# A change to a kernel

A Trainium2 kernel in raw Bass. Each change is traced through the code before it is run; then its result is given, and at the end why.

## The inputs

From the reference program:

~~~python
D_MODEL = 2048
BATCH = 1
SEQ = 512
DEPTH = 1
D_MIX = D_MODEL
NSA_HEADS = 8
NSA_KV_HEADS = 2
NSA_GROUP = NSA_HEADS // NSA_KV_HEADS
NSA_HEAD_DIM = 128
NSA_WIDTH = NSA_HEADS * NSA_HEAD_DIM
NSA_KV_WIDTH = NSA_KV_HEADS * NSA_HEAD_DIM
CMP_BLOCK = 32
CMP_STRIDE = 16
SLC_BLOCK = 64
SLC_TOP_N = 16
WINDOW = 512
SLC_QBLK = 64
WIN_QBLK = 128
RWKV_WIDTH = D_MIX - NSA_WIDTH
RWKV_HEAD_DIM = 64
RWKV_HEADS = RWKV_WIDTH // RWKV_HEAD_DIM
DECAY_LORA = 64
AAA_LORA = 64
SHIFT_COLS = 3 * RWKV_WIDTH + DECAY_LORA + AAA_LORA
NUM_BUCKETS = 32
MAX_DISTANCE = 1024
NORM_EPS = 1e-6
RWKV_GN_EPS = 64e-5
COL_Q = NSA_WIDTH
COL_KV = 6 * NSA_KV_WIDTH
COL_GATE = 3 * NSA_HEADS
COL_ZA = NSA_WIDTH
COL_ZB = RWKV_WIDTH
IN_COLS = COL_Q + COL_KV + COL_GATE + COL_ZA + SHIFT_COLS + COL_ZB
DEPTH_2 = 2
CHUNK = 64
Q_BLOCK = 128
N_MIXERS = 2
EPS = 1e-6
A_HEADS = 16
A_NOPE = 128
A_ROPE = 64
A_QK = A_NOPE + A_ROPE
A_V = 128
A_Q_LORA = 512
A_KV_LORA = 512
A_WIDTH = A_HEADS * A_V
def setup_inputs(seed=0):
    out = dict(first_inputs(seed))
    for name, value in second_inputs(seed + 1).items():
        if name != "x":
            out[name + "_2"] = value
    return out
def setup_inputs(seed=0):
    import zlib
    import numpy as np
    out = dict(_drawn_inputs(seed))
    spreads = {}
    factors = {'cmp_pos_k': 8.0,
     'rwkv_ln_b': 3.672,
     'a_norm_2': 8.0,
     'a_q_norm_2': 8.0,
     'a_kv_norm_2': 8.0,
     'a_q_gain_2': 8.0,
     'a_k_gain_2': 8.0,
     'b_norm_2': 4.89,
     'b_q_gain_2': 8.0,
     'b_k_gain_2': 8.0,
     'b_lambda_q2_2': 36.07,
     'b_lambda_k2_2': 9.693,
     'b_subln_2': 178.058,
     'b_lambda_q1_2': 2.824,
     'b_lambda_k1_2': 5.071}
    for name, (base, spread) in spreads.items():
        noise = np.random.default_rng([zlib.crc32(name.encode()), seed]).standard_normal(out[name].shape)
        drawn = base * np.exp(spread * noise) if base else spread * noise
        out[name] = __import__('jax').numpy.asarray(drawn.astype(out[name].dtype))
    for name, factor in factors.items():
        out[name] = (out[name] * factor).astype(out[name].dtype)
    return out
~~~

## The kernel

This version passes the check below. Parts that the changes do not touch are left out, as marked.

~~~python
from contextlib import ExitStack, contextmanager
import numpy as np
import concourse.bass as bass
from concourse import mybir
F32 = mybir.dt.float32
F32R = mybir.dt.float32r
I32 = mybir.dt.int32
ALU = mybir.AluOpType
ACT = mybir.ActivationFunctionType
AX = mybir.AxisListType.X
P = 128
T = 512
TB = T // P
# ... lines 14 to 18 left out
NH, NKV, HD = 8, 2, 128
# ... lines 20 to 27 left out
NBUCKET, MAXDIST = 32, 1024
# ... lines 29 to 33 left out
AH, AV = 16, 128
# ... lines 35 to 49 left out
    at, out = 0, {}
# ... lines 51 to 54 left out
def constants():
# ... lines 56 to 59 left out
        at, w = cols[name]
# ... lines 61 to 90 left out
    half = NBUCKET // 2
    large = half + (np.log(nf / np.float32(half)) / np.float32(np.log(MAXDIST / half)) * np.float32(half)).astype(np.int32)
    b = np.where(nd < half, nd, np.minimum(large, NBUCKET - 1))
# ... lines 94 to 103 left out
        at = base
# ... lines 105 to 124 left out
class Kernel:
    def __init__(self, nc, ctx, dram):
# ... lines 127 to 129 left out
        at = [aligned(nc)]
# ... lines 131 to 134 left out
        self.XL = self.sb("XL", [P, KT, T], F32R)
        self.RESR = nc.alloc_sbuf_tensor_at("RESR", [P, KT, T], F32R, offset=at[0])
        self.XHF = nc.alloc_sbuf_tensor_at("XHF", [P, KT, T], F32, offset=at[1])
        self.XLF = nc.alloc_sbuf_tensor_at("XLF", [P, KT, T], F32, offset=at[2])
        self.XHT, self.XLT = ([x[:, c, :] for c in range(KT)] for x in (self.XH, self.XL))
# ... lines 140 to 142 left out
        self.CR = nc.alloc_sbuf_tensor_at("CR", [P, 3, T], F32R, offset=at[3] + 4 * cc["bones"][0])
        self.PRM = self.sb("PRM", [P, 2 * P])
        at.append(aligned(nc))
        self.STG = self.sb("STG", [P, 2, T])
        self.STGR = nc.alloc_sbuf_tensor_at("STGR", [P, 2, T], F32R, offset=at[4])
        at = aligned(nc)
# ... lines 149 to 154 stand in the diff
        self.ONESR = self.sb("ONESR", [P, P], F32R)
        self.PSB = [ctx.enter_context(nc.psum_tensor(f"PS{i}", [P, T], F32)) for i in range(8)]
        self.PROJ = nc.dram_tensor("proj_scratch", [NPROJ, P, T], F32).ap()
        self.RESD = nc.dram_tensor("residual_scratch", [KT, P, T], F32).ap()
# ... lines 159 to 202 left out
        at, n = self.cc[name]
# ... lines 204 to 207 left out
        at, out = 0, []
# ... lines 209 to 215 left out
def f32(ap):
    return ap.bitcast(F32)
# ... lines 218 to 224 left out
        at = 0
# ... lines 226 to 243 left out
def start(k, st, res_out):
# ... lines 245 to 269 left out
    with k.block() as block:
# ... lines 271 to 342 left out
        def _(act):
            A = nc.scalar.activation
            def to_high(c):
                act.wait_ge(turned, c + 1)
                A(k.XH[:, c, :], TURN[c % 4][:, :], ACT.Copy, scale=k.prm("pre_g", c)).then_inc(high, 1)
            def copy(c):
                act.wait_ge(low, c + 1)
                A(k.RES[:, c, :], TURN[c % 4][:, :], ACT.Copy).then_inc(a_copied, 1)
# ... lines 351 to 370 left out
        def _(dve):
# ... lines 372 to 377 left out
            def to_low(c):
                dve.wait_ge(high, c + 1)
                V.scalar_tensor_tensor(out=k.XL[:, c, :], in0=TURN[c % 4][:, :], scalar=k.prm("pre_g", c), in1=f32(k.XH[:, c, :]), op0=ALU.mult, op1=ALU.subtract).then_inc(low, 1)
# ... lines 381 to 398 left out
class Stream:
# ... lines 400 to 427 left out
        at = 0
# ... lines 429 to 431 left out
    def split_high(self, act, n):
# ... lines 433 to 437 left out
        self.nc.scalar.activation(self.shaped(self.high, n), self.shaped(self.raw, n), ACT.Copy).then_inc(self.s_high, 1)
    def split_low(self, dve, n):
# ... lines 440 to 442 left out
        self.nc.vector.tensor_tensor(self.shaped(self.low, n), self.shaped(self.raw, n), f32(self.shaped(self.high, n)), ALU.subtract).then_inc(self.s_low, 1)
# ... lines 444 to 447 left out
        mm = self.nc.tensor.matmul
# ... lines 449 to 459 left out
        mm = self.nc.tensor.matmul
# ... lines 461 to 474 left out
        mm = self.nc.tensor.matmul
# ... lines 476 to 485 left out
        mm = self.nc.tensor.matmul
# ... lines 487 to 513 left out
    for half in (0, 8):
# ... lines 515 to 517 left out
        for half in (0, 8):
# ... lines 519 to 522 left out
        self.at = [0, 0, at]
# ... lines 524 to 539 left out
def nsa(k, st, tiles, ntile, res_out):
# ... lines 541 to 544 left out
    PTS = room.tiles(2 * TB)
    PT = [PTS[:, br * TB:(br + 1) * TB, :] for br in range(2)]
    W1 = PTS.rearrange("p a t -> p (a t)").rearrange("p (l e) -> p l e", e=P)
    VTF = room.take(4 * TB * HD)
    VT = VTF.rearrange("p (r g b d) -> p r g b d", r=2, g=NKV, b=TB)
    FB = VTF[:, 0:T + P]
# ... lines 551 to 558 left out
        at = l // STRIDE
# ... lines 560 to 572 left out
    NI, HG = 3 * TB, NH // NKV
# ... lines 574 to 587 left out
    ev_out = [k.sem(f"nsa_stored{j}") for j in range(2)]
# ... lines 589 to 606 left out
    with k.block() as block:
        @block.sync
        def _(sp):
# ... lines 610 to 617 left out
            def bias_row():
                sp.wait_ge(fb_c, 2)
                sp.dma_start(k.FBIAS, FB[0:NH, :]).then_inc(fb_out, 16)
# ... lines 621 to 625 left out
            def store(t):
                sp.wait_ge(evac_d, t + 1)
                j = features.index(t) % 2
                sp.dma_start(k.PROJ[tiles[t][1], :, :], EV[:, j, :]).then_inc(ev_out[j], 16)
# ... lines 630 to 651 left out
            def pair_inputs():
                sp.wait_ge(s_b, NI * 5)
                pair, low_rank, wa = first_pair_inputs(k)
                for c in (R0, K0, V0, WA0):
                    m = features.index(where[c])
                    sp.wait_ge(ev_out[m % 2], 16 * (m // 2) + 16)
# ... lines 658 to 672 left out
            for j in range(2):
                sp.wait_ge(ev_out[j], 16 * len(features[j::2]))
# ... lines 675 to 684 left out
        def _(pe):
# ... lines 686 to 754 left out
            def values(v):
                h, br = divmod(v, 3)
                O, g = B[4 + h % 2], h // HG
# ... lines 758 to 792 left out
        def _(act):
# ... lines 794 to 810 left out
            def copy(n):
# ... lines 812 to 815 left out
                if br == 2:
                    w = wid(n)
                    A(PTC[0:w, tb * P:(tb + 1) * P], B[2 + n % 2][0:w, 0:P], ACT.Copy).then_inc(s_pt, 1)
                else:
                    A(PT[br][:, 0:tb + 1, tb * P:(tb + 1) * P], B[2 + n % 2][:, 0:(tb + 1) * P].rearrange("p (b t) -> p b t", t=P), ACT.Copy).then_inc(s_pt, 1)
            def high(h):
# ... lines 822 to 824 left out
                A(r32(HL[:, 0, :]), TM, ACT.Copy).then_inc(s_xh, 1)
            act.wait_ge(z0, 4)
            for n, name in enumerate(("pos_k", "pos_v")):
                A(phases(KV[n][:, 2, :])[:, 0:CMP // STRIDE, :], by_phase(k.PRM[:, PC[name]:PC[name] + CMP]), ACT.Copy).then_inc(pos_c, 1)
# ... lines 829 to 854 left out
        def _(dve):
            V = nc.vector
            TTn, STT, TS = V.tensor_tensor, V.scalar_tensor_tensor, V.tensor_scalar
            def evac(t):
# ... lines 859 to 878 left out
                elif kind == "feature":
                    m = features.index(t)
                    if m >= 2:
                        dve.wait_ge(ev_out[m % 2], 16 * (m // 2))
# ... lines 883 to 903 left out
            def bias_rows():
                dve.wait_ge(fb_mm, 2)
                V.tensor_copy(FB[0:NH, 0:T], B[0][0:NH, :]).then_inc(fb_c, 1)
                V.tensor_copy(FB[0:NH, T:T + P], B[1][0:NH, 0:P]).then_inc(fb_c, 1)
# ... lines 908 to 927 left out
            def turned_values(n):
# ... lines 929 to 932 left out
                else:
                    V.tensor_copy(VT[:, n // 2, n % 2, :, :], src).then_inc(v_c, 1)
# ... lines 935 to 967 left out
            def low(h):
                dve.wait_ge(s_xh, h + 1)
                TTn(r32(HL[:, 1, :]), TM, HL[:, 0, :], ALU.subtract).then_inc(s_xl, 1)
# ... lines 971 to 1004 left out
class Marks:
    def __init__(self, k, tag, **order):
        self.order = {e: {n: j + 1 for j, n in enumerate(names)} for e, names in order.items()}
        self.sem = {e: k.sem(f"{tag}_{e}") for e in order}
        self.n = {e: len(names) for e, names in order.items()}
        self.next = dict.fromkeys(order, 0)
    def wait(self, eng, i, *steps):
        for s in steps if i >= 0 else ():
            e, name = s.split(".")
            eng.wait_ge(self.sem[e], i * self.n[e] + self.order[e][name])
    def did(self, instruction, e, name):
        assert self.order[e][name] == self.next[e] % self.n[e] + 1, (e, name, self.next[e] % self.n[e])
        self.next[e] += 1
        instruction.then_inc(self.sem[e], 1)
def rwkv(k, st, tiles, first, OU):
# ... lines 1020 to 1052 left out
    NL = len(LEVELS)
# ... lines 1054 to 1056 left out
    heads, halves, levels = range(2), range(2), range(1, NL)
    A_, B_, K_, V_ = 1, 2, 3, 4
# ... lines 1059 to 1100 left out
    def blk(b):
        return slice(b * P, (b + 1) * P)
# ... lines 1103 to 1114 left out
    with k.block() as block:
# ... lines 1116 to 1643 left out
        def _(dve):
# ... lines 1645 to 1648 left out
            TTn(M[:, 0, :], WA[:, 0:T], WA[:, 1:T + 1], ALU.subtract).then_inc(w_m, 1)
# ... lines 1650 to 1912 left out
class Angles:
# ... lines 1914 to 1944 left out
    def turns(self, dve, shift):
        V, ANG, KF, KI = self.k.nc.vector, self.ANG, self.KF, self.KI
        TWO_PI = float(2 * np.pi)
        c1 = 6.28125
        c2 = float(np.float32(np.floor((TWO_PI - c1) * 2 ** 21) / 2 ** 21))
        c3 = float(TWO_PI - c1 - c2)
# ... lines 1951 to 1954 left out
        for c in (c1, c2, c3):
# ... lines 1956 to 1958 left out
    def wrap(self, dve, out):
        V, ANG, KF = self.k.nc.vector, self.ANG, self.KF
        TWO_PI = float(2 * np.pi)
# ... lines 1962 to 1975 left out
def mixed_out(k, st, OU, angles, YL):
    nc = k.nc
    Y = k.AR[:, 8 * T:24 * T].rearrange("p (c t) -> p c t", t=T)
    SQ, ACC = k.STG, k.AR[:, 30 * T:31 * T]
# ... lines 1980 to 1989 left out
    with k.block() as block:
# ... lines 1991 to 2021 left out
        def _(act):
            nc.scalar.activation(k.XH[:, KT - 1, :], YL, ACT.Copy).then_inc(m_hi, 1)
# ... lines 2024 to 2052 left out
        def _(dve):
            nc.vector.memset(EPSC, EPS).then_inc(m_eps, 1)
            dve.wait_ge(m_hi, 1)
            nc.vector.tensor_tensor(k.XL[:, KT - 1, :], YL, f32(k.XH[:, KT - 1, :]), ALU.subtract).then_inc(m_lo, 1)
# ... lines 2057 to 2083 left out
def latent_units(st, w, wq, wkv, w_out):
# ... lines 2085 to 2091 left out
    NP = AH // 2
# ... lines 2093 to 2106 left out
    for i in range(1, NP):
# ... lines 2108 to 2112 left out
    VU[NP - 1] = kv_unit(NP - 1, P)
# ... lines 2114 to 2116 left out
def latent(k, st, units, res_out):
    nc, d = k.nc, k.d
    B, C = k.PSB, k.c
    heads, steps, halves = range(2), range(TB), range(2)
    NP = AH // 2
# ... lines 2122 to 2130 left out
    KNH, KNL, QNH = ([k.EXTR[:, 2 * n + j, :] for j in halves] for n in range(3))
    QRH = k.EXTR[:, 6, :]
    QNL = [k.ARR[:, j, :] for j in halves]
    QRL, KRH, KRL = (k.ARR[:, n, :] for n in (2, 3, 4))
    take(5 * T)
    KF, KRF, QRF, SGT = tiles(2), take(T), take(T), tiles(2)
    take(T)
    SQ, SWS = tiles(3), take(T)
    XA, XB = (x[:, 0:8, :] for x in (k.XHF, k.XLF))
    S_ = XA[:, 0:4, :].rearrange("p (j e) t -> p j e t", j=2)
    Z = [XA[:, 4:6, :], XA[:, 6:8, :]]
# ... lines 2142 to 2147 stand in the diff
    DM, COS, SIN = k.angles()
    RAW = k.AR[:, 8 * T:16 * T].rearrange("p (a t) -> p a t", t=T)
    GT, SG, RN = k.STG, (SGT[:, 0, :], SGT[:, 1, :]), SWS
    Y = k.AR[:, 8 * T:24 * T].rearrange("p (c t) -> p c t", t=T)
    FIRST = [B[2], B[3], B[5], B[6]]
    CH_, CL = ([k.RESR[:, 8 * x + c, :] for c in range(8)] for x in halves)
    XO = {1: (k.XHT[8:], k.XLT[8:]), 0: (CH_, CL)}
    RT = [COS, SIN] + [DM[:, b, :] for b in range(TB)]
    SQO, ACC = k.STG, KPR
    NHI = [k.XHT[c] for c in range(8)] + [k.XLT[c] for c in range(8)]
    NLO = [k.ARR[:, c, :] for c in range(KT)]
    SB, TBK, OB, FB, MB = B[0:2], B[2:4], B[4], B[5:7], B[7]
    OBK = (MB, FB[0], FB[1])
    TURNED, COLS = (MB, SB[0]), KPR[:, 0:TB * KT]
    AU, KU, QRU, QNU, VU, OU = units
    AT = 25
    UT = KU[1]
    N = Marks(k, "mlap",
              pe=["k0", "k1", "kt0", "kt1", "rk0", "rk1", "qr", "qn0", "qn1", "qns"],
              act=["sk0", "sk1", "rootk", "kh0", "kh1", "krh", "sqr", "sq0", "sq1", "rootq"],
# ... lines 2168 to 2176 stand in the diff
        st.by[QNU[i]] = lambda eng, i=i: N.wait(eng, i, "pe.qn1")
        st.by[VU[i]] = lambda eng, i=i: V_.wait(eng, i, "pe.b")
    O = Marks(k, "mlao", pe=["v0", "v1"], dve=["o0", "o1", "lo"], act=["hi"])
    kp_q, kp_s, kp_m, kp_c, gk = (k.sem("kpe_" + x) for x in ("square", "step", "mul", "sums", "gains"))
    a_evac, a_sig, a_sq, a_sum, a_col, a_mean, a_root, a_rec, a_spread, a_norm, a_hi, a_lo = (k.sem("lat_" + x) for x in (
        "evacuated", "sigmoid", "squares", "summed", "columns", "mean", "root", "recip", "spread", "normed", "hi", "lo"))
    ev_out = [k.sem(f"lat_stored{j}") for j in halves]
# ... lines 2184 to 2188 left out
    def bank_of(t):
        return FIRST[t] if t < 4 else TBK[t % 2]
    z_in = [k.sem(f"mla_gate_in{j}") for j in halves]
# ... lines 2192 to 2196 left out
    def blk(b):
        return slice(b * P, (b + 1) * P)
    def half(j):
        return slice(j * 2 * P, (j + 1) * 2 * P)
    def slot(i):
        return 8 + 2 * i if i < 4 else 2 * (i - 4)
    def spilled(i):
        return 4 <= i < NP - 2
    NSPILL = NP - 6
    with k.block() as block:
        @block.sync
        def _(sp):
            def gate_store(g):
                sp.wait_ge(a_gate, g + 1)
                sp.dma_start(k.PROJ[AG0 + g, :, :], GT[:, g % 2, :]).then_inc(ev_out[g % 2], 16)
            def gates(i):
                if i >= 2:
                    O.wait(sp, i - 2, "dve.lo")
# ... lines 2215 to 2218 left out
                for j in halves:
                    sp.wait_ge(ev_out[j], 16 * i + 16)
                sp.dma_start(Z[i % 2], k.PROJ[AG0 + 2 * i:AG0 + 2 * i + 2, :, :].rearrange("c p t -> p c t")).then_inc(z_in[i % 2], 16)
            def spill(i):
                O.wait(sp, i, "dve.lo")
                for x, buf in enumerate((HI, Z[i % 2])):
                    sp.dma_start(k.MIXD[x][slot(i):slot(i) + 2, :, :].rearrange("c p t -> p c t"), buf).then_inc(o_spill, 16)
            def back():
                V_.wait(sp, NP - 1, "pe.b")
                sp.wait_ge(o_spill, 32 * NSPILL)
                for x in halves:
                    sp.dma_start(f32(k.RESR[:, 8 * x:8 * x + 2 * NSPILL, :]), k.MIXD[x][0:2 * NSPILL, :, :].rearrange("c p t -> p c t")).then_inc(x_back, 16)
            def residual(n):
# ... lines 2232 to 2234 left out
                elif n == 2:
                    S.wait(sp, NP - 1, "dve.b31")
# ... lines 2237 to 2245 left out
            for t in range(2, AT):
                for h in halves:
# ... lines 2248 to 2255 left out
            gate_store(2 * NP - 1)
            gates(0)
            for i in range(NP):
# ... lines 2259 to 2262 left out
                if i + 1 < NP:
                    gates(i + 1)
                st.load(sp, UT + 4 * i + 6)
                if i == NP - 1:
# ... lines 2267 to 2270 left out
            for n in range(KT):
                for m in halves:
                    if UT + 4 * NP + 4 + 2 * n + m < OU[KT - 1, 0] + 5:
                        st.load(sp, UT + 4 * NP + 4 + 2 * n + m)
# ... lines 2275 to 2280 left out
        def _(pe):
            mm = nc.tensor.matmul
            ident = C("ident")
            def key(i, e):
# ... lines 2285 to 2289 left out
                N.did(st.features(pe, KU[i], FB[e][:, :], e * P, CH_, CL, 4), "pe", f"k{e}")
            def sums(src, at, n=1):
                for tb in steps:
                    last = mm(MB[:, at + tb * n:at + (tb + 1) * n], src[:, blk(tb)], C("cmask") if n == 2 else C("ones", 0, 1), start=True, stop=True)
                return last
            def keys_turned(i, e):
# ... lines 2296 to 2300 left out
                    if i == 0:
                        pe.wait_ge(kp_c, 1)
                for tb in steps:
                    last = nc.tensor.transpose(MB[:, blk(tb)], KF[:, e, blk(tb)], ident)
                N.did(last, "pe", f"kt{e}")
# ... lines 2306 to 2312 stand in the diff
            def rotary(i):
                N.wait(pe, i, "dve.kr0")
                N.did(st.features(pe, QRU[i], FB[0][:, :], 0, CH_, CL, 0), "pe", "qr")
            def query(i, e):
                if e:
# ... lines 2318 to 2320 left out
                N.did(st.features(pe, QNU[i], FB[1 - e][:, :], e * P, CH_, CL, 0), "pe", f"qn{e}")
# ... lines 2322 to 2326 left out
            def value(i, j):
                if i + 1 < NP:
# ... lines 2329 to 2331 left out
                V_.did(st.tokens(pe, VU[i], FB[j], (2 * j, 2 * j + 1), CH_, CL, 4), "pe", "ab"[j])
            def scores(i, u):
# ... lines 2334 to 2341 left out
                for e in heads:
                    mm(SB[e][:, :], QNH[e][:, blk(u)], KNH[e], start=True, stop=False)
                    mm(SB[e][:, :], QNH[e][:, blk(u)], KNL[e], start=False, stop=False)
                    mm(SB[e][:, :], QNL[e][:, blk(u)], KNH[e], start=False, stop=False)
                for q, x in ((QRH, KRH), (QRH, KRL), (QRL, KRH)):
                    for e in heads:
                        last = mm(SB[e][:, :], q[rows(e), blk(u)], x[rows(e), :], start=False, stop=(q is QRL))
                S.did(last, "pe", f"s{u}")
            def turned(i, u):
# ... lines 2351 to 2374 stand in the diff
                    if n == 0:
# ... lines 2376 to 2382 stand in the diff
                    pe.wait_ge(x_back, 32)
                elif n == 0 and part == 1:
                    O.wait(pe, NP - 1, "dve.lo")
                st.matmuls(pe, OU[n, h], OBK[n % 3], *XO[h], 0, h == 1, h == 0, part)
            def first_tiles():
                def ready(c):
# ... lines 2389 to 2391 left out
                    for b in steps:
                        last = nc.tensor.transpose(TURNED[c % 2][:, blk(b)], k.RES[:, c, blk(b)], ident)
                    last.then_inc(h_turn, 1)
                    pe.wait_ge(h_lo, c + 1)
                for h in halves:
                    st.pair(pe, (AU[0, h], AU[1, h]), TBK, k.XHT, k.XLT, 8 * h, h == 0, h == 1, ready)
            def tile(t):
                if t >= 4:
                    pe.wait_ge(a_evac, t - 3 if t < 6 else t - 1)
                for h in halves:
                    st.matmuls(pe, AU[t, h], bank_of(t), k.XHT, k.XLT, 8 * h, h == 0, h == 1)
                    if t == 2 and h == 0:
                        pe.wait_ge(h_rec, 2)
                        for b in steps:
                            last = nc.tensor.transpose(OB[:, blk(b)], RSA[:, blk(b)], ident)
# ... lines 2407 to 2414 left out
            def latent_sums(x):
                pe.wait_ge(a_sum, 4 * x + 4)
                for b in steps:
                    last = mm(SB[x][:, b:b + 1], RN[:, blk(b)], C("ones", 0, 1), start=True, stop=True)
                last.then_inc(a_col, 1)
            def latent_factors(x):
                pe.wait_ge(a_rec, 2 * x + 2)
                for b in steps:
                    last = nc.tensor.transpose(SB[x][:, blk(b)], RN[:, blk(b)], ident)
                last.then_inc(a_spread, 1)
            def rotary_key():
                pe.wait_ge(kp_q, 1)
                for tb in steps:
                    last = mm(MB[:, tb:tb + 1], SQ[:, 2, blk(tb)], C("cmask", 0, 1), start=True, stop=True)
# ... lines 2429 to 2439 left out
            for i in range(NP):
                q = i + 1
                more = q < NP
# ... lines 2443 to 2460 left out
                if more:
                    for e in heads:
# ... lines 2463 to 2481 left out
            values(NP - 1, 1)
# ... lines 2483 to 2489 left out
            S.wait(pe, NP - 1, "dve.b31")
# ... lines 2491 to 2493 left out
        def _(act):
            A = nc.scalar.activation
            def key_square(i, e):
                N.wait(act, i, f"pe.kt{e}")
                N.wait(act, i - 1, "pe.qns", "dve.meank")
                for tb in steps:
                    last = A(SQ[:, e, blk(tb)], MB[:, blk(tb)], ACT.Square, accum_out=KS[:, e * TB + tb:e * TB + tb + 1])
                N.did(last, "act", f"sk{e}")
            def rotary_square(i):
                N.wait(act, i, "dve.qg")
                N.wait(act, i - 1, "pool.sa0", "pool.sa1")
                N.did(A(SQ[:, 2, :], FB[0][:, :], ACT.Square), "act", "sqr")
            def query_square(i, e):
                N.wait(act, i, f"dve.cq{e}", f"pe.rk{e}")
                N.did(A(SQ[:, e, :], FB[1 - e][:, :], ACT.Square), "act", f"sq{e}")
            def key_high(i, e):
                N.wait(act, i, f"dve.kg{e}")
                S.wait(act, i - 1, "pe.s3")
                N.did(A(KNH[e], KF[:, e, :], ACT.Copy), "act", f"kh{e}")
            def swapped(x, e):
                r = 64 * e
                A(SWS[r:r + 32, :], x[r + 32:r + 64, :], ACT.Copy, scale=-1.0)
                return A(SWS[r + 32:r + 64, :], x[r:r + 32, :], ACT.Copy)
# ... lines 2517 to 2525 left out
            def rotary_key_high(i):
                N.wait(act, i, "dve.kr1")
                S.wait(act, i - 1, "pe.s3")
                N.did(A(KRH, KRF, ACT.Copy), "act", "krh")
            def rotary_high(i):
                W.wait(act, i, "dve.qa")
                S.wait(act, i - 1, "pe.s3")
                W.did(A(QRH, QRF, ACT.Copy), "act", "qrh")
            def root(i, x):
                at = 0 if x == "k" else 2 * TB
                N.wait(act, i, "dve.mean" + x)
                N.did(A(RS[:, at:at + 2 * TB], RM[:, at:at + 2 * TB], ACT.Sqrt), "act", "root" + x)
# ... lines 2538 to 2544 stand in the diff
                    x = S_[:, u % 2, e, :]
                    S.wait(act, i, f"dve.m{u}{e}")
                    S.did(A(x, x, ACT.Exp, bias=MX[:, j:j + 1], accum_out=MX[:, 4 + j:5 + j]), "act", f"x{u}{e}")
            def copy(i, u):
                if u == 0:
                    O.wait(act, i - 1, "pe.v1")
                if u == 2:
# ... lines 2552 to 2558 stand in the diff
                    if spilled(i - 1):
                        act.wait_ge(o_spill, 32 * (i - 4))
                    x = r32(HI)
                else:
                    if i >= 4:
                        V_.wait(act, NP - 1, "pe.b")
                    x = k.XH[:, slot(i):slot(i) + 2, :] if i < 4 else k.RESR[:, slot(i):slot(i) + 2, :]
                O.did(A(x, Z[i % 2], ACT.Copy), "act", "hi")
# ... lines 2567 to 2580 left out
            def split_ahead(x):
                for c in range(4 * x, 4 * x + 4):
                    act.wait_ge(a_norm, c + 1)
                    A(CH_[c], RAW[:, c, :], ACT.Copy).then_inc(a_hi, 1)
# ... lines 2585 to 2588 left out
            def residual_high(n):
                added(act, n)
                A(k.XHT[n], k.RES[:, n, :], ACT.Copy, scale=k.prm("a_norm", n)).then_inc(h_hi, 1)
            def residual_square(n):
                act.wait_ge(h_turn, n + 1)
                for b in steps:
                    last = A(GT[:, n % 2, blk(b)], TURNED[n % 2][:, blk(b)], ACT.Square, accum_out=COLS[:, b * KT + n:b * KT + n + 1])
# ... lines 2596 to 2613 left out
            for t in range(2, AT):
                for h in halves:
# ... lines 2616 to 2627 left out
            for i in range(NP):
                q = i + 1
                more = q < NP
                exps(i, 0)
                st.split_high(act, UT + 4 * i + 3)
                if 1 <= i < NP - 1:
# ... lines 2634 to 2668 left out
            high(NP - 1)
            last = UT + 4 * NP + 3
            for n in range(KT):
# ... lines 2672 to 2678 left out
                A(NHI[n], RT[n % 6], ACT.Copy, scale=k.prm("b_norm", n)).then_inc(o_hi, 1)
        @block.gpsimd
        def _(pool):
# ... lines 2682 to 2686 left out
            for x in halves:
# ... lines 2688 to 2695 left out
            for i in range(NP):
                N.wait(pool, i - 1, "pool.sa1")
                for e in heads:
                    N.wait(pool, i, f"act.kh{e}")
                    S.wait(pool, i - 1, "pe.s3")
                    N.did(Pt(KNL[e], KF[:, e, :], f32(KNH[e]), ALU.subtract), "pool", f"kl{e}")
                N.wait(pool, i, "act.krh")
                N.did(Pt(KRL, KRF, f32(KRH), ALU.subtract), "pool", "krl")
# ... lines 2704 to 2707 left out
                W.did(Pt(QRL, QRF, f32(QRH), ALU.subtract), "pool", "qrl")
                W.wait(pool, i, "pool.qrl")
                rotary_added(i, 1)
            N.wait(pool, NP - 1, "pool.sa1")
# ... lines 2712 to 2719 left out
        def _(dve):
# ... lines 2721 to 2724 left out
            def key_copy(i, e):
                N.wait(dve, i, f"pe.k{e}")
                N.wait(dve, i - 1, f"pool.kl{e}")
                do(f"ck{e}", V.tensor_copy(KF[:, e, :], FB[e][:, :]))
            def query_copy(i, e):
                N.wait(dve, i, f"pe.qn{e}")
                S.wait(dve, i - 1, "pe.s3")
                do(f"cqh{e}", V.tensor_copy(QNH[e], FB[1 - e][:, :]))
                N.wait(dve, i, f"dve.cqh{e}")
                do(f"cq{e}", TTn(QNL[e], FB[1 - e][:, :], f32(QNH[e]), ALU.subtract))
# ... lines 2735 to 2738 left out
            def key_diagonals(i):
# ... lines 2740 to 2742 left out
                for e in heads:
                    r = RS[:, e * TB:(e + 1) * TB].unsqueeze(2).broadcast_to([P, TB, P])
                    do(f"dg{e}", V.tensor_copy(SQ[:, e, :].rearrange("p (b t) -> p b t", t=P), r))
            def keys(i):
                N.wait(dve, i - 1, "pool.krl")
                for e in heads:
                    N.wait(dve, i, f"pe.rk{e}")
                    x = KF[:, e, :]
                    do(f"kg{e}", STT(out=x, in0=x, scalar=GK, in1=FB[e][:, :], op0=ALU.mult, op1=ALU.mult))
                    do(f"kr{e}", TTn(KRF[rows(e), :], KPR[rows(e), :], FB[e][rows(e), :], ALU.mult))
            def rotary_gain(i):
                N.wait(dve, i, "pe.qr")
                W.wait(dve, i - 1, "pool.qrl")
                do("qg", TS(QRF, FB[0][:, :], k.prm("q_gain", 1), None, ALU.mult))
# ... lines 2757 to 2770 left out
            def bias(i, u):
                S.wait(dve, i, f"pe.s{u}")
                N.wait(dve, i, "dve.rq")
                for e in heads:
                    j = 2 * (u % 2) + e
                    x = S_[:, u % 2, e, :]
                    if u < 2:
                        R.wait(dve, i - 1, f"pe.t{u + 2}{e}")
                    else:
                        R.wait(dve, i, f"pe.t{u - 2}{e}")
# ... lines 2781 to 2784 left out
            def scale(i, u):
                for e in heads:
                    j = 2 * (u % 2) + e
                    x = S_[:, u % 2, e, :]
                    S.wait(dve, i, f"act.x{u}{e}")
# ... lines 2790 to 2795 stand in the diff
                    dve.wait_ge(z_in[i % 2], 16 * (i // 2) + 16)
                z = Z[i % 2][:, :, half(j)]
                O.did(TTn(z, OB[:, :].rearrange("p (e q) -> p e q", e=2), z, ALU.mult), "dve", f"o{j}")
            def low(i):
                O.wait(dve, i, "act.hi")
                x = slice(slot(i), slot(i) + 2)
                if spilled(i):
                    O.did(TTn(r32(Z[i % 2]), Z[i % 2], HI, ALU.subtract), "dve", "lo")
                elif i < 4:
                    O.did(TTn(k.XL[:, x, :], Z[i % 2], f32(k.XH[:, x, :]), ALU.subtract), "dve", "lo")
                else:
                    O.did(TTn(k.RESR[:, 8 + slot(i):10 + slot(i), :], Z[i % 2], f32(k.RESR[:, x, :]), ALU.subtract), "dve", "lo")
# ... lines 2808 to 2811 left out
            def out_low(n):
                dve.wait_ge(o_hi, n + 1)
                STT(out=NLO[n], in0=RT[n % 6], scalar=k.prm("b_norm", n), in1=f32(NHI[n]), op0=ALU.mult, op1=ALU.subtract).then_inc(o_lo, 1)
            def evac(t):
                g = t - KPE_TILE - 1
                st.used(dve, AU[t, 1])
                if g >= 2:
                    dve.wait_ge(ev_out[g % 2], 16 * (g // 2))
# ... lines 2820 to 2825 left out
            def residual(n):
                STT(out=Y[:, n, :], in0=Y[:, n, :], scalar=k.prm("post_g", n), in1=OB[:, :], op0=ALU.mult, op1=ALU.mult).then_inc(h_y, 1)
# ... lines 2828 to 2830 left out
            def residual_low(n):
                dve.wait_ge(h_hi, n + 1)
                STT(out=k.XLT[n], in0=k.RES[:, n, :], scalar=k.prm("a_norm", n), in1=f32(k.XHT[n]), op0=ALU.mult, op1=ALU.subtract).then_inc(h_lo, 1)
# ... lines 2834 to 2843 left out
            def row_spread():
                dve.wait_ge(h_spread, 1)
                V.tensor_copy(RSA, OB[:, :]).then_inc(h_rec, 1)
# ... lines 2847 to 2858 left out
            def split_behind(x):
                for c in range(4 * x, 4 * x + 4):
                    dve.wait_ge(a_hi, c + 1)
                    TTn(CL[c], RAW[:, c, :], f32(CH_[c]), ALU.subtract).then_inc(a_lo, 1)
# ... lines 2863 to 2897 left out
            for t in range(2, AT):
                for h in halves:
# ... lines 2900 to 2912 left out
            for i in range(NP):
                q = i + 1
                more = q < NP
# ... lines 2916 to 2924 left out
                st.split_low(dve, UT + 4 * i + 3)
                if 1 <= i < NP - 1:
                    low(i - 1)
                if more:
                    st.split_low(dve, UT + 4 * i + 4)
# ... lines 2930 to 2947 stand in the diff
                    query_factors(q)
# ... lines 2949 to 2959 stand in the diff
            for n in range(KT):
                for u in range(last, OU[n, 0] + 4):
                    st.split_low(dve, u)
                last = max(last, OU[n, 0] + 4)
# ... lines 2964 to 2969 left out
def diff_units(st, w, w_out):
    U0 = len(st.units)
    for h in range(BH):
        for c0 in (BQ0, BK0):
            for c in range(2):
                for half in (0, 8):
                    st.add(w, (c0 + 2 * h + c) * P, half, 8)
        for q in range(4):
            st.add(w, (BV0 + 2 * h) * P, 4 * q, 4, 2 * P)
        for c in range(2):
            for half in (0, 8):
                st.add(w, (BG0 + 2 * h + c) * P, half, 8)
    order = [(n, h) for h in range(2) for n in range(NFIRST)] + [(n, h) for n in range(NFIRST, KT) for h in range(2)]
    return U0, {(n, h): st.add(w_out, n * P, 8 * h, 8) for n, h in order}
def layer3(k, st, units, carry):
# ... lines 2985 to 2988 left out
    XH, XL, ACC = carry
# ... lines 2990 to 3006 left out
    DM, PT = tiles(TB), tiles(TB)
    PTH, PTL = k.XH[:, 12:16, :], k.EXTR[:, 2:6, :]
# ... lines 3009 to 3011 left out
    VTH = [[values_of(k.XL[:, 12 + 2 * j + c, :]) for c in HALF] for j in HALF]
    VTL = [[values_of(x) for x in pair] for pair in ((k.CR[:, 0, :], k.CR[:, 1, :]), (k.CR[:, 2, :], k.EXTR[:, 6, :]))]
    SQ, HL = tiles(2, 2), tiles(4, 2)
    SQH, SQL, TMH, TML = k.STGR, k.SQR, k.EXTR[:, 1, :], k.EXTR[:, 0, :]
# ... lines 3016 to 3022 left out
    PI, CI = PT[:, 0, :].bitcast(I32), PT[:, 1, :].bitcast(I32)
    PF, CF, ANG = PT[:, 2, :], PT[:, 3, :], TM[:, 0, :]
# ... lines 3025 to 3027 left out
    FB, SB, TBK, OB, MB = B[0:2], B[2:4], B[4], B[5:7], B[7]
    OUB = [*FB, *OB, MB]
    OUTD = [nc.dram_tensor(f"diff_out_{x}", [KT, P, T], F32).ap() for x in ("hi", "lo")]
    BACK = [(k.XH[:, 0:4, :], 0), (k.XH[:, 4:8, :], 1), (k.XL[:, 0:4, :], 2)]
# ... lines 3032 to 3047 left out
    def blk(b):
        return slice(b * P, (b + 1) * P)
# ... lines 3050 to 3053 left out
    def ob(b):
        return OB if b + 1 < BH else SB
# ... lines 3056 to 3062 left out
    with k.block() as block:
        @block.sync
        def _(sp):
# ... lines 3066 to 3079 left out
            for hi, g in BACK:
                st.used(sp, U0 + NPU - (1 if g == 2 else 2))
                lo = f32(k.ARR[:, 4 * g:4 * g + 4, :])
# ... lines 3083 to 3107 left out
        def _(pe):
            mm = nc.tensor.matmul
            def tile(p, i):
# ... lines 3111 to 3113 left out
                for h in HALF if t else (1,):
                    st.matmuls(pe, U0 + 2 * t + h, FB[t % 2], XH, XL, 8 * h, h == 0, h == 1)
            def scores(a, u):
# ... lines 3117 to 3119 left out
                for c in HALF:
                    if nth(a, u):
                        pe.wait_ge(v_bias, 2 * nth(a, u) - 1 + c)
                    mm(SB[c][:, :], QNH[c][:, blk(u)], KNH[c], start=True, stop=False)
                    mm(SB[c][:, :], QNH[c][:, blk(u)], KNL[c], start=False, stop=False)
                    mm(SB[c][:, :], QNL[c][:, blk(u)], KNH[c], start=False, stop=True).then_inc(p_scores, 1)
            def turned(a, u):
# ... lines 3127 to 3129 left out
                for b in range(TB):
                    last = nc.tensor.transpose(TBK[:, blk(b)], place(a, u)[:, 0, blk(b)], C("ident"))
                last.then_inc(p_turned, 1)
            def values(b, halves=HALF):
# ... lines 3134 to 3139 left out
                for j in halves:
                    out = ob(b)[j][:, :]
                    for x in range(TB):
                        vh, vl = (v[b % 2][x // 2][:, x % 2, blk(j)] for v in (VTH, VTL))
                        mm(out, vh, PTH[:, x, :], start=(x == 0), stop=False)
                        mm(out, vh, PTL[:, x, :], start=False, stop=False)
                        last = mm(out, vl, PTH[:, x, :], start=False, stop=(x == TB - 1))
# ... lines 3147 to 3163 left out
            def queries_turned(p, c):
# ... lines 3165 to 3169 left out
                for b in range(TB):
                    last = nc.tensor.transpose(MB[:, blk(b)], QF[:, c, blk(b)], C("ident"))
                last.then_inc(p_qt, 1)
            def key_factors(p):
# ... lines 3174 to 3177 left out
                for c in HALF:
                    pe.wait_ge(g_sqlo, 2 * p + c + 1)
                    mm(OB[c][:, :], k.ONESR[:, :], SQH[:, c, :], start=True, stop=False)
                    mm(OB[c][:, :], k.ONESR[:, :], SQL[:, c, :], start=False, stop=True).then_inc(p_rk, 1)
# ... lines 3182 to 3190 left out
            def row_norm():
                mm(OB[0][:, :], C("ones"), ACC, start=True, stop=True).then_inc(p_rs, 1)
# ... lines 3193 to 3287 left out
        def _(pool):
            Pt = nc.gpsimd.tensor_tensor
            def out_squares(b):
# ... lines 3291 to 3295 left out
                Pt(TML, TM[:, 0, :], f32(TMH), ALU.subtract).then_inc(g_olo, 1)
            for p in range(BH):
                if p >= 2:
                    out_squares(p - 2)
                for c in HALF:
                    pool.wait_ge(a_sqhi, 2 * p + c + 1)
                    Pt(SQL[:, c, :], SQ[:, c, :], f32(SQH[:, c, :]), ALU.subtract).then_inc(g_sqlo, 1)
        @block.scalar
        def _(act):
# ... lines 3305 to 3312 left out
            def copy(a, u):
# ... lines 3314 to 3318 left out
                Ac(PTH[:, :, blk(u)], TBK[:, :].rearrange("p (b t) -> p b t", t=P), ACT.Copy).then_inc(a_pt, 1)
# ... lines 3320 to 3331 left out
            def square_high(p, c):
# ... lines 3333 to 3335 left out
                Ac(SQH[:, c, :], SQ[:, c, :], ACT.Copy).then_inc(a_sqhi, 1)
            def query_high(p):
                if p:
                    act.wait_ge(p_scores, NS * p)
                for c in HALF:
                    act.wait_ge(v_evac, evacs(p, c))
                    Ac(QNH[c], QF[:, c, :], ACT.Copy).then_inc(a_qhi, 1)
            def key_high(p):
                if p:
                    act.wait_ge(p_scores, NS * p)
                for c in HALF:
                    act.wait_ge(v_key, 2 * p + c + 1)
                    Ac(KNH[c], KF[:, c, :], ACT.Copy).then_inc(a_khi, 1)
            def root(p):
# ... lines 3350 to 3353 left out
                for c in HALF:
                    act.wait_ge(p_rk, 2 * p + c + 1)
                    Ac(SQ[:, c, :], OB[c][:, :], ACT.Sqrt, scale=1.0 / HD, bias=LM[:, 6:7]).then_inc(a_kroot, 1)
# ... lines 3357 to 3370 left out
            def high(b):
                for j in HALF:
# ... lines 3373 to 3380 left out
                    Ac(x, TM[:, j, :], ACT.Copy).then_inc(a_hi, 1)
            def out_copy(n):
# ... lines 3383 to 3385 left out
                Ac(OC[n % 2], TBK[:, :].rearrange("p (b c) -> p b c", c=P), ACT.Copy).then_inc(a_oc, 1)
# ... lines 3387 to 3477 left out
        def _(dve):
# ... lines 3479 to 3484 left out
            def lam():
                dve.wait_ge(a_lam, 1)
                TTn(LM[:, 4:5], LM[:, 3:4], LM[:, 2:3], ALU.subtract).then_inc(v_lam, 1)
# ... lines 3488 to 3509 left out
            def row_norm():
                dve.wait_ge(p_rs, 2)
                TS(RB, OB[0][:, :], 1.0 / D, EPS, ALU.mult, ALU.add).then_inc(v_rs, 1)
                TS(RC, OB[1][:, 0:TB], 1.0 / D, EPS, ALU.mult, ALU.add).then_inc(v_rs, 1)
# ... lines 3514 to 3517 left out
            def evac(p, i):
                c = i % 2
                if i in (4, 5):
# ... lines 3521 to 3524 left out
                    for j in HALF:
                        b = 2 * c + j
                        TS(high[:, j, :], FB[c][:, 2 * P * j:2 * P * j + 2 * P], RC[:, b:b + 1], None, ALU.mult).then_inc(v_vhi, 1)
# ... lines 3528 to 3540 left out
                TTn(out, FB[c][:, :], RB, ALU.mult).then_inc(v_evac, 1)
# ... lines 3542 to 3545 left out
            def bias(a, u):
# ... lines 3547 to 3551 left out
                for c in HALF:
                    dve.wait_ge(p_scores, 2 * g + c + 1)
                    STT(out=place(a, u)[:, c, :], in0=SB[c][:, :], scalar=RQ[a % 2][:, c * TB + u:c * TB + u + 1], in1=DM[:, u, :], op0=ALU.mult, op1=ALU.subtract).then_inc(v_bias, 1)
# ... lines 3555 to 3585 left out
            def query_low(p):
                for c in HALF:
                    dve.wait_ge(a_qhi, 2 * p + c + 1)
                    TTn(QNL[c], QF[:, c, :], f32(QNH[c]), ALU.subtract).then_inc(v_qlo, 1)
            def key_low(p):
                for c in HALF:
                    dve.wait_ge(a_khi, 2 * p + c + 1)
                    TTn(KNL[c], KF[:, c, :], f32(KNH[c]), ALU.subtract).then_inc(v_klo, 1)
            def probs_low(a, u):
                dve.wait_ge(a_pt, nth(a, u) + 1)
                TTn(PTL[:, :, blk(u)], TBK[:, :].rearrange("p (b t) -> p b t", t=P), f32(PTH[:, :, blk(u)]), ALU.subtract).then_inc(v_ptl, 1)
# ... lines 3597 to 3606 left out
            def low(b):
                for j in HALF:
                    dve.wait_ge(a_hi, 2 * b + j + 1)
                    if b >= BH - 2:
                        TTn(XL[2 * b + j], TM[:, j, :], f32(XH[2 * b + j]), ALU.subtract).then_inc(v_lo, 1)
                    else:
                        TTn(r32(HL[:, 2 + j, :]), TM[:, j, :], HL[:, j, :], ALU.subtract).then_inc(v_lo, 1)
# ... lines 3614 to 3729 left out
    last = diff_units(st, dram["b_w_in_2"][0, :, :], dram["b_w_out_2"][0, :, :])
# ... lines 3731 to 3762 left out
~~~

## The check

Each version is built for the chip and then run in the instruction-level simulator with its race detector on. The run must end, and the outputs must be finite and agree with the reference within bounds. A version can fail by a data race, a semaphore race, a deadlock, NaN or inf, wrong values, a read of memory that it has not written, or a refusal by the build. The simulator fills memory that was never written with NaN and refuses most reads of bytes that still belong to an earlier tile.

## Change 1, to the kernel above

~~~diff
--- before.py
+++ after.py
@@ -149,6 +149,7 @@
         self.AR = self.sb("AR", [P, ARENA])
         self.ARR = nc.alloc_sbuf_tensor_at("ARR", [P, KT, T], F32R, offset=at + 4 * 8 * T)
         self.SQR = nc.alloc_sbuf_tensor_at("SQR", [P, 2, T], F32R, offset=at + 4 * 24 * T)
+        self.RSR = nc.alloc_sbuf_tensor_at("RSR", [P, T], F32R, offset=at + 4 * 31 * T)
         at = aligned(nc)
         self.EXT = self.sb("EXT", [P, EXTRA, T])
         self.EXTR = nc.alloc_sbuf_tensor_at("EXTR", [P, EXTRA, T], F32R, offset=at)
@@ -2142,6 +2143,10 @@
     PT = XB[:, 0:4, :].rearrange("p a t -> p (a t)").rearrange("p (e b q) -> p e b q", e=2, b=TB)
     VT = XB[:, 4:6, :].rearrange("p a t -> p (a t)").rearrange("p (b n) -> p b n", b=TB)
     HI = XB[:, 6:8, :]
+    PTR = k.XL[:, 0:4, :].rearrange("p a t -> p (a t)").rearrange("p (e b q) -> p e b q", e=2, b=TB)
+    VTR = k.XL[:, 4:6, :].rearrange("p a t -> p (a t)").rearrange("p (b n) -> p b n", b=TB)
+    PTL = [x.rearrange("p a t -> p (a t)").rearrange("p (b q) -> p b q", b=TB) for x in (k.ARR[:, 9:11, :], k.STGR)]
+    VTL = [x.rearrange("p (b n) -> p b n", b=2) for x in (k.ARR[:, 11, :], k.RSR)]
     KPR, RSA = (k.AR[:, n * T:(n + 1) * T] for n in (30, 31))
     RM, RS, RQ, KS = take(24, 1), take(16, 1), [take(8, 1), take(8, 1)], take(8, 1)
     MX, GK, KPC = take(12, 1), take(1, 1), take(TB, 1)
@@ -2168,9 +2173,9 @@
               pool=["kl0", "kl1", "krl", "sa0", "sa1"],
               dve=["ck0", "ck1", "meank", "reck", "dg0", "dg1", "kg0", "kr0", "kg1", "kr1", "qg", "cqh0", "cq0", "cqh1", "cq1", "meanq", "recq", "rq"])
     W = Marks(k, "mlar", dve=["sws", "qc", "qa"], act=["sw", "qrh"], pool=["qrl"])
-    V_ = Marks(k, "mlav", pe=["a", "b"], act=["a", "b"])
+    V_ = Marks(k, "mlav", pe=["a", "b"], act=["a", "b"], dve=["a", "b"])
     S = Marks(k, "mlas", pe=[f"s{u}" for u in steps], dve=[f"{x}{u}{e}" for u in steps for e in heads for x in "bm"], act=[f"x{u}{e}" for u in steps for e in heads])
-    R = Marks(k, "mlat", dve=[f"{x}{u}{e}" for u in steps for e in heads for x in "rp"], pe=[f"t{u}{e}" for u in steps for e in heads], act=[f"c{u}{e}" for u in steps for e in heads])
+    R = Marks(k, "mlat", dve=[f"{x}{u}{e}" for u, xs in ((0, "rp"), (1, "rp"), (0, "l"), (2, "rp"), (1, "l"), (2, "l"), (3, "rp"), (3, "l")) for e in heads for x in xs], pe=[f"t{u}{e}" for u in steps for e in heads], act=[f"c{u}{e}" for u in steps for e in heads])
     for i in range(NP):
         st.by[KU[i]] = lambda eng, i=i: N.wait(eng, i, "pe.k1")
         st.by[QRU[i]] = lambda eng, i=i: N.wait(eng, i, "pe.qr")
@@ -2306,7 +2311,7 @@
             def key_factors(i, e):
                 N.wait(pe, i, f"dve.dg{e}")
                 if i:
-                    V_.wait(pe, i - 1, f"act.{'ab'[e]}")
+                    V_.wait(pe, i - 1, f"dve.{'ab'[e]}")
                 for tb in steps:
                     last = nc.tensor.transpose(FB[e][:, blk(tb)], SQ[:, e, blk(tb)], ident)
                 N.did(last, "pe", f"rk{e}")
@@ -2351,24 +2356,27 @@
                 for e in heads:
                     R.wait(pe, i, f"dve.p{u}{e}")
                     if u:
-                        R.wait(pe, i, f"act.c{u - 1}{e}")
+                        R.wait(pe, i, f"dve.l{u - 1}{e}")
                     elif i:
-                        R.wait(pe, i - 1, f"act.c3{e}")
+                        R.wait(pe, i - 1, f"dve.l3{e}")
                     else:
                         pe.wait_ge(a_evac, AT)
                     for b in range(TB):
                         last = nc.tensor.transpose(TBK[e][:, blk(b)], S_[:, u % 2, e, blk(b)], ident)
                     R.did(last, "pe", f"t{u}{e}")
             def values(i, j):
-                R.wait(pe, i, f"act.c{2 * j + 1}1")
-                V_.wait(pe, i, "act.b")
+                R.wait(pe, i, f"dve.l{2 * j + 1}1")
+                V_.wait(pe, i, "dve.b")
                 if j:
                     O.wait(pe, i, "dve.o0")
                 else:
                     O.wait(pe, i - 1, "dve.o1")
                 for e in heads:
                     for b in range(TB):
-                        last = mm(OB[:, half(e)], VT[:, b, blk(e)], PT[:, e, b, :], start=(b == 0), stop=(b == TB - 1))
+                        vh, vl, ph, pl = VTR[:, b, blk(e)], VTL[b // 2][:, b % 2, blk(e)], PTR[:, e, b, :], PTL[e][:, b, :]
+                        mm(OB[:, half(e)], vh, ph, start=(b == 0), stop=False)
+                        mm(OB[:, half(e)], vh, pl, start=False, stop=False)
+                        last = mm(OB[:, half(e)], vl, ph, start=False, stop=(b == TB - 1))
                 O.did(last, "pe", f"v{j}")
             def out_unit(n, h, part=None):
                 if h == 1 and n < 3:
@@ -2376,7 +2384,7 @@
                         N.wait(pe, NP - 1, "dve.meanq")
                         O.wait(pe, 3, "dve.lo")
                     else:
-                        V_.wait(pe, NP - 1, f"act.{'ab'[n - 1]}")
+                        V_.wait(pe, NP - 1, f"dve.{'ab'[n - 1]}")
                 elif h == 1:
                     pe.wait_ge(o_evac, n - 2)
                 elif n == 0 and part == 0:
@@ -2538,7 +2546,7 @@
             def value_copy(i, j):
                 V_.wait(act, i, "pe." + "ab"[j])
                 O.wait(act, i - 1, "pe.v1")
-                V_.did(A(VT[:, 2 * j:2 * j + 2, :], FB[j][:, :].rearrange("p (b n) -> p b n", b=2), ACT.Copy), "act", "ab"[j])
+                V_.did(A(VTR[:, 2 * j:2 * j + 2, :], FB[j][:, :].rearrange("p (b n) -> p b n", b=2), ACT.Copy), "act", "ab"[j])
             def exps(i, u):
                 for e in heads:
                     j = 2 * (u % 2) + e
@@ -2552,7 +2560,7 @@
                     O.wait(act, i, "pe.v0")
                 for e in heads:
                     R.wait(act, i, f"pe.t{u}{e}")
-                    R.did(A(PT[:, e, :, blk(u % 2)], TBK[e][:, :].rearrange("p (b t) -> p b t", t=P), ACT.Copy), "act", f"c{u}{e}")
+                    R.did(A(PTR[:, e, :, blk(u % 2)], TBK[e][:, :].rearrange("p (b t) -> p b t", t=P), ACT.Copy), "act", f"c{u}{e}")
             def high(i):
                 O.wait(act, i, "dve.o1")
                 if spilled(i):
@@ -2790,6 +2798,22 @@
                     R.did(V.reciprocal(MX[:, 8 + j:9 + j], MX[:, 4 + j:5 + j]), "dve", f"r{u}{e}")
                     R.wait(dve, i, f"dve.r{u}{e}")
                     R.did(TS(x, x, MX[:, 8 + j:9 + j], None, ALU.mult), "dve", f"p{u}{e}")
+            def turned_low(i, u):
+                if i == 0 and u == 0:
+                    for j in halves:
+                        dve.wait_ge(ev_out[j], 16 * NP)
+                if u == 0:
+                    O.wait(dve, i - 1, "pe.v1")
+                if u == 2:
+                    O.wait(dve, i, "pe.v0")
+                for e in heads:
+                    R.wait(dve, i, f"act.c{u}{e}")
+                    x = PTL[e][:, :, blk(u % 2)]
+                    R.did(TTn(x, TBK[e][:, :].rearrange("p (b t) -> p b t", t=P), PT[:, e, :, blk(u % 2)], ALU.subtract), "dve", f"l{u}{e}")
+            def value_low(i, j):
+                V_.wait(dve, i, "act." + "ab"[j])
+                O.wait(dve, i - 1, "pe.v1")
+                V_.did(TTn(VTL[j], FB[j][:, :].rearrange("p (b n) -> p b n", b=2), VT[:, 2 * j:2 * j + 2, :], ALU.subtract), "dve", "ab"[j])
             def output(i, j):
                 O.wait(dve, i, f"pe.v{j}")
                 if j == 0:
@@ -2930,18 +2954,24 @@
                 scale(i, 1)
                 if not more:
                     st.split_low(dve, UT + 4 * i + 4)
+                turned_low(i, 0)
                 bias(i, 2)
                 if more:
                     key_means(q)
                     scale(i, 2)
+                    value_low(i, 0)
+                    turned_low(i, 1)
                     key_diagonals(q)
+                    value_low(i, 1)
                     keys(q)
                     bias(i, 3)
                     output(i, 0)
                     rotary_gain(q)
+                    turned_low(i, 2)
                     scale(i, 3)
                     st.split_low(dve, UT + 4 * i + 5)
                     query_copy(q, 0)
+                    turned_low(i, 3)
                     rotary_turn(q)
                     st.split_low(dve, UT + 4 * i + 6)
                     query_copy(q, 1)
@@ -2949,11 +2979,16 @@
                 else:
                     st.split_low(dve, UT + 4 * i + 5)
                     scale(i, 2)
+                    value_low(i, 0)
+                    turned_low(i, 1)
+                    value_low(i, 1)
                     low(i - 1)
                     bias(i, 3)
                     output(i, 0)
+                    turned_low(i, 2)
                     st.split_low(dve, UT + 4 * i + 6)
                     scale(i, 3)
+                    turned_low(i, 3)
             output(NP - 1, 1)
             low(NP - 1)
             last = UT + 4 * NP + 3
~~~

### Trace

1. The hunks, in order.
- a. New `RSR`, F32R `[P, T]`, at `AR` column `31 * T`, the bytes of `RSA`.
- b. New views: `PTR`, `VTR` (F32R names of the bytes of `PT`, `VT`, since `XB` is `XLF[:, 0:8]`); `PTL` = `ARR[:, 9:11]` and `STGR`; `VTL` = `ARR[:, 11]` and `RSR`.
- c. `V_` gains `dve` marks a, b; the `R` dve order gains eight `l` marks.
- d. `key_factors`, `turned`, `values`, `out_unit` wait on dve marks in place of act marks.
- e. `values` issues three F32R matmuls per block into `OB`.
- f. `value_copy` and `copy` write `VTR`, `PTR`.
- g. New `turned_low` (reads `TBK[e]`, `PT`, writes `PTL`) and `value_low` (reads `FB[j]`, `VT`, writes `VTL`), with their calls.

2. Marks order. `did` asserts the sequence. The declared `R` dve order is r/p of u=0, r/p of u=1, l0, r/p 2, l1, l2, r/p 3, l3: 24 names. The `more` branch calls scale 1, turned_low 0, scale 2, turned_low 1, turned_low 2, scale 3, turned_low 3; the last branch calls the same sequence. Each `scale` gives r, p per head and each `turned_low` gives l per head, matching the comprehension's nesting. `V_` dve goes a then b in both branches. No assertion fires.

3. Where the new buffers lie. `ARR[:, n]` is `AR` tile 8+n. `QNL`, `QRL`, `KRH`, `KRL` hold `ARR` 0 to 4 (tiles 8 to 12), hence `take(5 * T)`, which puts the allocator at tile 13. Then `KF` 13 and 14, `KRF` 15, `QRF` 16, `SGT` 17 and 18, the unnamed `take(T)` 19, `SQ` 20 to 22, `SWS` 23. The definition of `take` is left out; this count assumes a start at tile 8. It agrees with the change: `ARR[:, 9:11]` is tiles 17 and 18, exactly `SGT`, and `ARR[:, 11]` is tile 19, the unnamed tile. So `PTL[0]` lies on `SG`, `PTL[1]` on `GT`/`SQO`, `VTL[0]` on a free tile, `VTL[1]` on `RSA`. `RSA` already occupies tile 31, so `RSR` adds no space.

4. Shapes and legality. `PTL[e]` is 1024 elements as `[P, 4, 256]`; `[:, :, blk(u % 2)]` is `[P, 4, 128]`, like the rearranged `TBK[e]`. `VTL[j]` is `[P, 2, 256]`, like `FB[j]` and `VT[:, 2j:2j+2]`. In `values`, `vl` is `[P, 128]`, `pl` is `[P, 256]`, and both operands of every matmul are F32R. Each new subtraction has one PSUM input and one SBUF input; the Trainium skill, PSUM — Partial Sum Buffer, allows VectorE one tensor input from PSUM.

5. Accumulation. Head 0 runs twelve matmuls into `OB[:, 0:256]`, `start` on the first only. Head 1's `start` clears the bank's bits after head 0 has issued its last matmul, and matmuls complete in program order; data stays. The sum vh·ph + vh·pl + vl·ph omits only the low-by-low term, a product of two rounding residues.

6. Can `turned_low(0, 0)` overwrite `GT` during a gate store? It waits `ev_out[j] >= 16 * NP` = 128. `gate_store(g)` runs for g up to 15, eight stores per parity, 8 × 16 = 128, the final count. All stores have landed. `SG` is consumed in forming the gates that those stores wait for through `a_gate`; the lines using `SG` are left out. `RSA` is written by `row_spread` and transposed at tile 2, before `a_evac` reaches `AT`, which `turned(0, 0)` awaits; `value_low(0, 1)` follows `turned_low(0, 1)`, downstream of that. Any later reader of `RSA` is left out.

7. `TBK[e]` reuse. Chain for u: `pe.t` → `act.c` → `dve.l` → next `pe.t`. `turned_low` waits `act.c{u}{e}`, so ScalarE and VectorE never share the bank, and `PT` is written before it is read. For i=0, u=1 `turned` waits `dve.l0e` (counts 9, 10); for i=3, u=0 it waits `l3e` of trip 2 (48+23, 48+24). The dropped `act.c` waits are implied by the `l` marks.

8. `PTL` and `PT` overwrite. `values(i, 0)` waits `dve.l11`, the later of l00, l01, l10, l11 on one counter. `turned_low(i, 2)` waits `pe.v0`, `turned_low(i, 0)` waits `pe.v1` of i−1; u=1 and u=3 follow those waits on the same queue. `copy(i, 2)` rewrites `PT` block 0, read by `l0e`: it waits `pe.v0`, downstream of `l11`. `copy(i+1, 0)` waits `pe.v1`, downstream of `l31`. Ordered.

9. `FB` and `VTL`. `value_low(i, j)` waits `act.a`/`act.b` and `pe.v1` of i−1. `key_factors(q, e)` and `out_unit` now wait the dve marks before writing `FB`. `value_copy(i+1)` rewrites `VT` after `pe.v1` of i, which waited `dve.b`. Could another TensorE write reach `FB[e]` between `value(i, e)` and `key_factors(q, e)`? `rotary(q)` waits `dve.kr0`, and `query` follows; both are downstream of `rk`. `key(q+1)` is a trip later. On the last trip the `out_unit` waits cover `OBK[1]`, `OBK[2]`.

10. Deadlock. The TensorE and ScalarE loop orders are left out, so only dependencies can be traced. New VectorE waits: `turned_low(i, 0)` needs `pe.v1` of i−1, which needs `l31`, `dve.b` and `o0` of i−1, all issued in the previous trip. `value_low(i, 0)` needs `value(i, 0)`, which writes `FB[0]` after `ck0` of q; `key_means(q)` stands earlier and depends on `ck0`, so that copy is earlier on the queue. `turned_low(i, 1)` needs `turned(i, 1)`, which needs `p1e` and `l0e`, both earlier; it stands before `key_diagonals(q)`, so TensorE must issue `turned(i, 1)` before `key_factors(q)`. `value_low(i, 1)` stands before `keys(q)`; `value(i, 1)` must precede `key_factors(q, 1)`, as the old `act.b` wait already required, but it must now also not sit behind anything needing `keys(q)`. `turned_low(i, 2)` precedes `scale(i, 3)` and needs `turned(i, 2)` and `copy(i, 2)`, after `v0`, which `output(i, 0)` has already awaited. `turned_low(i, 3)` precedes `rotary_turn(q)` and `query_copy(q, 1)`. Whether `copy(i, 3)` sits behind a ScalarE step needing those is in unprinted lines. The printed lines form no cycle.

11. The tail. `residual(2)` on the sync queue waits `dve.b31` of the last trip and fills one tile of `RT` (`COS`, `SIN`, `DM`), none of them new buffers. `SQO` (`STG`) and `NLO` (`ARR` 9 to 11) are rewritten in the output phase. `out_low(n)` waits `o_hi`, issued on ScalarE after `high(NP - 1)`, which waits `dve.o1`, downstream of `pe.v1`, the last read of `PTL` and `VTL`. The `SQO` writer is left out; it depends on `out_unit` results, and those with h=0, part 1 wait `dve.lo` of trip 7, also downstream of `v1`.

12. Weighing. No printed line yields a fault. The riskiest new access is the write of `PTL[1]` over `GT` while gate stores may be reading it, closed by `dve.wait_ge(ev_out[j], 16 * NP)`. Residual risk lies in unprinted queue orders (deadlock) and unprinted users of `SG` and `RSA` (race). The forecast is a pass.

Verdict before the run: it passes the check (chance of passing: 66 in 100).

### Result

The version read memory that it had not written, or went out of bounds.

~~~text
RuntimeError: Attempt to read data for sbuf tensor XLF_51 (id: 11) accessed memory that's potentially conflicting with
  - XL (line 184, 
~~~

## Trying a fix

The message, cut after "XL (line 184,", says that a read through the tensor XLF touched bytes which the simulator holds as XL's. The change renamed the writes: `copy` now writes `PTR` and `value_copy` writes `VTR`, both views of `k.XL`. `turned_low` then subtracts `PT`, and `value_low` subtracts `VT`, which are `XB` views and so `k.XLF` on the same bytes. Semaphores order each read after its write, but the name is that of the other allocation. The read of `PT` or `VT` in these new subtractions set the fault off. A repair has to read the rounded values as F32 under the writer's tensor. `f32(PTR[...])` and `f32(VTR[...])` do so, as printed `low` does with `f32(k.XH[...])`. Writing through XLF instead would touch more lines. Both reads need it.

~~~diff
--- before.py
+++ after.py
@@ -2810,9 +2810,9 @@
                     R.wait(dve, i, f"act.c{u}{e}")
                     x = PTL[e][:, :, blk(u % 2)]
-                    R.did(TTn(x, TBK[e][:, :].rearrange("p (b t) -> p b t", t=P), PT[:, e, :, blk(u % 2)], ALU.subtract), "dve", f"l{u}{e}")
+                    R.did(TTn(x, TBK[e][:, :].rearrange("p (b t) -> p b t", t=P), f32(PTR[:, e, :, blk(u % 2)]), ALU.subtract), "dve", f"l{u}{e}")
             def value_low(i, j):
                 V_.wait(dve, i, "act." + "ab"[j])
                 O.wait(dve, i - 1, "pe.v1")
-                V_.did(TTn(VTL[j], FB[j][:, :].rearrange("p (b n) -> p b n", b=2), VT[:, 2 * j:2 * j + 2, :], ALU.subtract), "dve", "ab"[j])
+                V_.did(TTn(VTL[j], FB[j][:, :].rearrange("p (b n) -> p b n", b=2), f32(VTR[:, 2 * j:2 * j + 2, :]), ALU.subtract), "dve", "ab"[j])
             def output(i, j):
                 O.wait(dve, i, f"pe.v{j}")
~~~

Both subtractions now read under XL, the name that ScalarE wrote, and the matmuls in `values` read the same name, so this refusal should go. `PTL` and `VTL` are already written and read under one name each. No bytes, marks or waits change. The remaining risk was hidden by the early stop: a deadlock in the left-out queue orders, or a left-out reader of `STG`, `SGT` or `RSA` under its old name. A pass is likelier than not. Chance of passing: 73 in 100.

The patched version passed the check.

The run confirms that reading `f32(PTR[...])` and `f32(VTR[...])` ends the refusal, and neither feared risk showed; no run tested one edit alone, and the patched version was not run on a chip. Addresses, waits and values stay as before, so only the check's naming rule is met; nothing is given up.

## Why change 1 failed

The rule comes from the check's description and the message: most reads are refused while the bytes belong to another tensor name. In the passing kernel `copy` and `value_copy` wrote `PT` and `VT`, and `values` read them, all under `XLF`. With the two names at one offset (lines partly left out), the waits already ordered the new reads, so only the checker objects; a chip was not run.

The trace in hindsight. Step 1 recorded that `PTR` and `VTR` are "F32R names of the bytes of `PT`, `VT`" and that the writes moved to them, but no step asked who still writes `PT` or `VT`. Step 7 closed the point with "`PT` is written before it is read", as if an ordered write to the same bytes counted whatever the name. After the change no printed line writes `PT` or `VT`. Step 8 ("`copy(i, 2)` rewrites `PT` block 0") and step 9 ("`value_copy(i+1)` rewrites `VT`") use the old names too. The order they give holds for the bytes, but the writes go through `PTR` and `VTR`.

The printed code showed the form: `probs_low` reads `f32(PTH[:, :, blk(u)])`, through the tensor written. Step 12 was false in saying "No printed line yields a fault". The access it called riskiest, the write of `PTL[1]` over `GT`, gave no fault in the patched version, whose run passed.

To carry over. When a change moves a write to another tensor allocated over the same SBUF bytes, or adds a read of such bytes, list every read of those bytes and check that it goes through the tensor last written, by a bitcast such as `f32(...)` where the dtype differs. A semaphore wait orders the read but does not satisfy the simulator's ownership check.
